# A change to a kernel

A Trainium2 kernel in raw Bass. Each change is traced through the code before it is run; then its result is given, and at the end why.

## The inputs

From the reference program:

~~~python
D_MODEL = 1024
BATCH = 1
SEQ = 512
DEPTH = 1
MEM_LEN = 256
HEAD_DIM = 64
ATTN_WIDTH = D_MODEL // 2
N_Q_HEADS = ATTN_WIDTH // HEAD_DIM
N_KV_HEADS = N_Q_HEADS // 4
Q_PER_KV = N_Q_HEADS // N_KV_HEADS
WINDOW = 128
BLOCK = 128
CONV_CH = D_MODEL // 4
CONV_WIDTH = 31
MEM_WIDTH = D_MODEL // 4
N_MEM_HEADS = MEM_WIDTH // HEAD_DIM
MIX_WIDTH = ATTN_WIDTH + CONV_CH + MEM_WIDTH
ROPE_THETA = 500000.0
ROPE_DIM = HEAD_DIM // 4
D_FF = 256 * math.ceil(8 * D_MODEL / 3 / 256)
EPS = 1e-6
Q_COLS = N_Q_HEADS * HEAD_DIM
KV_COLS = N_KV_HEADS * HEAD_DIM
GLU_COLS = 2 * CONV_CH
MQ_COLS = N_MEM_HEADS * HEAD_DIM
IN_COLS = Q_COLS + 2 * KV_COLS + GLU_COLS + MQ_COLS
SPLITS = [Q_COLS, Q_COLS + KV_COLS, Q_COLS + 2 * KV_COLS, Q_COLS + 2 * KV_COLS + GLU_COLS]
DEPTH_2 = 2
N_MIXERS = 2
N_HEADS = 16
N_KV_HEADS_2 = 4
GROUP = N_HEADS // N_KV_HEADS_2
IDX_HEADS = 8
IDX_DIM = 64
TOPK_MAX = 256
Q_BLOCK = 128
ROPE_THETA_2 = 10000.0
CONV_WIDTH_2 = 3
NORM_EPS = 1e-6
def setup_inputs(seed=0):
    out = dict(first_inputs(seed))
    for name, value in second_inputs(seed + 1).items():
        if name != "x":
            out[name + "_2"] = value
    return out
def setup_inputs(seed=0):
    import zlib
    import numpy as np
    out = dict(_drawn_inputs(seed))
    spreads = {}
    factors = {'g_q': 7.972,
     'g_k': 7.877,
     'sinks': 64.0,
     'b_dw': 3.859,
     'g_conv_ln': 2.918,
     'b_conv_ln': 8.0,
     'g_mem': 8.0,
     'g_mq': 8.0,
     'g_mk': 8.0,
     'norm1_g_2': 4.602,
     'norm2_g_2': 7.299,
     'attn_q_norm_g_2': 8.0,
     'attn_k_norm_g_2': 8.0,
     'idx_k_ln_g_2': 8.0,
     'idx_k_ln_b_2': 8.0}
    for name, (base, spread) in spreads.items():
        noise = np.random.default_rng([zlib.crc32(name.encode()), seed]).standard_normal(out[name].shape)
        drawn = base * np.exp(spread * noise) if base else spread * noise
        out[name] = __import__('jax').numpy.asarray(drawn.astype(out[name].dtype))
    for name, factor in factors.items():
        out[name] = (out[name] * factor).astype(out[name].dtype)
    return out
~~~

## The kernel

This version passes the check below. Parts that the changes do not touch are left out, as marked.

~~~python
from contextlib import ExitStack
import math
import numpy as np
import concourse.bass as bass
from concourse import mybir
ALU = mybir.AluOpType
ACT = mybir.ActivationFunctionType
F32 = mybir.dt.float32
F32R = mybir.dt.float32r
BF16 = mybir.dt.bfloat16
I32 = mybir.dt.int32
AX_X = mybir.AxisListType.X
P = 128
T = 512
D = 1024
KC = D // P
FF = 2816
FC = FF // P
M = 256
TT = T // P
MT = M // P
HD = 64
HV = HD + 1
RING = 4
LEAD = 3
WT = KC * P
DOWN_CUTS = (0, 6, 12, 17, 22)
UP_JOBS = 2 * FC
DOWN_JOBS = 4 * KC
ADA = 512
ADA_STEPS = 2 * 6 * D // ADA
ADA_PER_FFN = 8
# ... lines 33 to 62 left out
        self.sem, self.keys, self.given = sem, list(keys), 0
# ... lines 64 to 69 left out
def build(nc, A, out):
    ctx = ExitStack()
    with ctx:
        def sem(name):
            return ctx.enter_context(nc.semaphore(name))
        def keep(name, cols, dt=F32):
            return ctx.enter_context(nc.sbuf_tensor(name, [P, cols], dt))
        x = keep("x", KC * T)
        h_hi = keep("h_hi", KC * T, F32R)
        h_lo = keep("h_lo", KC * T, F32R)
        w_raw = keep("w_raw", RING * WT)
        w_hi = keep("w_hi", RING * WT, F32R)
        w_lo = keep("w_lo", RING * WT, F32R)
        tmp = keep("tmp", 4 * T)
        ssum = keep("ssum", T)
        ada_raw = keep("ada_raw", 2 * 2 * ADA)
        ada_sum = keep("ada_sum", ADA)
        ps = ctx.enter_context(nc.psum_tensor("ps", [P, 8 * T], F32))
        def stage_memory(wanted):
            with ExitStack() as s:
                return [s.enter_context(nc.sbuf_tensor(n, [P, c], dt)) for n, c, dt in wanted]
        hid_hi, hid_lo = stage_memory([("hid_hi", FC * T, F32R), ("hid_lo", FC * T, F32R)])
# ... lines 92 to 99 left out
        _, outA_lo, outA_hi = stage_memory([("under_outA", 4 * P, F32), ("outA_lo", KC * T, F32R), ("outA_hi", KC * T, F32R)])
        (matsB, _, qB, kB, vB, qi, ki, _, dmask, score, relu, pB, pTB, qnB, hsB, hrB, ropB, kraw,
         ident16B, mask16B, qscB, qnsB, osbB) = \
            stage_memory([
# ... lines 104 to 106 left out
                ("pTB", 4 * T, F32), ("qnB", 2 * T, F32), ("hsB", 2 * T, F32), ("hrB", T, F32), ("ropB", 2 * T, F32),
                ("kraw", T, F32), ("ident16B", P, BF16), ("mask16B", 2 * P, BF16), ("qscB", 64, F32), ("qnsB", 64, F32),
# ... lines 109 to 114 stand in the diff
        keep("stage_room", 2 * FC * T)
        ones = keep("ones", P)
        cols = keep("cols", NCOLS)
        modc = keep("modc", 2 * 6 * KC)
# ... lines 119 to 126 left out
        small = keep("small", 4 * 12)
        top8 = keep("top8", 8)
        shifted = keep("shifted", 8)
        qstd = keep("qstd", 8 * 8)
# ... lines 131 to 136 stand in the diff
        tab_one, tab_two, tab_sin, tab_cos = (ada_raw[:, n * T:(n + 1) * T] for n in range(4))
        def bank(n):
            return ps[:, n * T:(n + 1) * T]
        def chunk(t, k, width=T):
            return t[:, k * width:(k + 1) * width]
# ... lines 142 to 144 left out
        def f32(ap):
            return ap.bitcast(F32)
# ... lines 147 to 151 left out
        TILES_A = ["g0", "a0", "kA", "g1", "a1", "vA", "qA0", "qA1", "qA2", "qA3", "mq0", "mq1",
                   "mk0", "mk1", "mv0", "mv1"]
        TILES_B = ["ki", "wi", "qi0", "qi1", "qi2", "qi3", "vB0", "vB1", "kB0", "kB1"] + [f"qB{t}" for t in range(8)]
        first_job, at = {}, 0
# ... lines 156 to 167 left out
        w_in = [sem(f"w_in{s}") for s in range(RING)]
        w_hi_done = sem("w_hi_done")
        w_lo_done = sem("w_lo_done")
        job_done = sem("job_done")
        silu_done = sem("silu_done")
        hid_done = sem("hid_done")
        hid_hi_done = sem("hid_hi_done")
        hid_lo_done = sem("hid_lo_done")
# ... lines 176 to 206 left out
        y_lo_done = sem("y_lo_done")
        out_done = sem("out_done")
# ... lines 209 to 214 stand in the diff
        SPREAD_AT = {n: (0, 2) if n else (1, 0) for n in RAW}
        SHIFTED = range(3, 7)
        def ada_from(n):
            return 2 if n == 0 else 1
# ... lines 219 to 408 left out
        def after(eng, marks, key):
            eng.wait_ge(marks.sem, marks.value[key])
# ... lines 411 to 416 stand in the diff
            def load(first, i, step, src):
                slot, width = first % RING, src.shape[-1]
                sp.wait_ge(w_lo_done, i * step + (first + 1))
                sp.dma_start(w_raw[:, slot * WT:slot * WT + width], src).then_inc(w_in[slot], 16)
# ... lines 421 to 424 left out
            def ffn(n):
                J = first_job[f"ffn{n}"]
                if n:
                    for s in range(4):
                        up_tile(n, 0, s)
# ... lines 430 to 436 stand in the diff
                             .rearrange("a p n -> (a p) n"))
            def project(stage, count):
                J = first_job[stage]
                with sp.Fori(0, count // 4) as i:
                    for s in range(4):
                        load(J + s, i, 4, tile_of(WEIGHTS[stage], i * 4 + s))
            sp.dma_start(cols[:, :], A["cols"]).then_inc(consts_in, 16)
# ... lines 444 to 451 left out
            def swap_halves(t):
# ... lines 453 to 464 left out
                half = 8 if t in TILES_A else HD // 2
# ... lines 466 to 494 left out
        def _(pool):
# ... lines 496 to 518 left out
            def split(first):
                slot = first % RING
                pool.wait_ge(w_hi_done, first + 1)
                pool.wait_ge(w_lo_done, first + RING)
                for half in range(2):
                    at = slot * WT + half * WT // 2
                    low = pool.tensor_tensor(w_lo[:, at:at + WT // 2], w_raw[:, at:at + WT // 2],
                                             f32(w_hi[:, at:at + WT // 2]), ALU.subtract)
                low.then_inc(w_lo_done, 1)
# ... lines 528 to 608 left out
        def _(pe):
# ... lines 610 to 622 left out
            def moving(k, lo=0, width=T):
                return h_hi[:, k * T + lo:k * T + lo + width], h_lo[:, k * T + lo:k * T + lo + width]
# ... lines 625 to 640 left out
            def first_two(js, n, pairs=1):
# ... lines 642 to 649 left out
                for pair in range(pairs):
                    last = pair == pairs - 1
# ... lines 652 to 666 left out
            def ffn(n):
                J = first_job[f"ffn{n}"]
                N = 2 * n
                def up(i, first=False, normed_first=None):
                    if first:
                        first_two(J, N, RAW_PAIRS.get(N, 1))
                    if normed_first == 0:
                        pe.wait_ge(hid_done, i * 2 + (n * FC + 1))
                        take(J + 1, i)
                        for k in range(KC):
                            pe.wait_ge(h_lo_done, N * KC + k + 1)
                            for s in range(2):
                                mm = product(None, bank(s), [(weights(J + s, k), moving(k))], k == 0, k == KC - 1)
                                if k == KC - 1:
                                    mm.then_inc(job_done, 1)
                    for s in range(2 * RAW_PAIRS.get(N, 1) if first else 2 if normed_first == 0 else 0, 4):
                        if s % 2 == 0:
                            pe.wait_ge(hid_done, i * 2 + (n * FC + s // 2 + 1))
                        take(J + s, i)
# ... lines 686 to 695 stand in the diff
                        take(js, i, 8)
                        c0, c1 = DOWN_CUTS[part], DOWN_CUTS[part + 1]
                        product(None, bank(4 + tile),
                                [(weights(js, c - c0), (chunk(hid_hi, c), chunk(hid_lo, c))) for c in range(c0, c1)],
                                part == 0, part == 3).then_inc(job_done, 1)
# ... lines 701 to 709 stand in the diff
                with pe.Fori(0, KC // 4) as i:
                    for s in range(4):
# ... lines 712 to 747 left out
            def tile_job(tiles, stage, m, n_norm, between):
# ... lines 749 to 752 left out
                dest = tile_bank(t)
# ... lines 754 to 1036 left out
            def valuesB(pair):
                _, j, b = pair
# ... lines 1039 to 1066 left out
        def _(act):
            def split(first, i, step):
                slot = first % RING
                act.wait_ge(w_in[slot], i * (16 * step // RING) + 16 * (first // RING + 1))
                act.wait_ge(job_done, i * step + (first + 1))
                act.activation(chunk(w_hi, slot, WT), chunk(w_raw, slot, WT), ACT.Copy).then_inc(w_hi_done, 1)
            def lead(first, i=0, step=4):
                if first + LEAD < JOBS or step > 4:
                    split(first + LEAD, i, step)
# ... lines 1076 to 1083 left out
            def norm(n, shift):
# ... lines 1085 to 1093 left out
                if n == 0:
                    for early in range(RING, RING + 2):
                        split(RAW[n] + early, 0, 4)
                for k in range(KC):
                    act.wait_ge(normed, KC * n + k + 1)
                    if k < KC - 1:
# ... lines 1100 to 1106 stand in the diff
                        act.activation(ada_sum[:, :], ada_sum[:, :], ACT.Silu).then_inc(silu_done, 1)
            def tables(which, sign):
                after(act, g_misc, (which, "clamp"))
                act.activation(tab_sin, tab_one, ACT.Sin, scale=sign).then_inc(a_misc.at((which, "sin")), 1)
                act.activation(tab_two, tab_one, ACT.Abs).then_inc(a_misc.at((which, "abs")), 1)
                after(act, a_misc, (which, "abs"))
                act.activation(tab_cos, tab_two, ACT.Sin, bias=tiny[:, 1:2], scale=-1.0)\
                    .then_inc(a_misc.at((which, "cos")), 1)
# ... lines 1115 to 1121 stand in the diff
                                lead(J + 3, i)
                        elif not (first and s == 0):
# ... lines 1124 to 1129 stand in the diff
                            act.wait_ge(gate_scaled, n + 2 if n else u + 1)
                            if n < 2:
                                act.activation(chunk(tmp, u), chunk(tmp, u), ACT.Silu).then_inc(silu_done, 1)
                            else:
                                act.activation(chunk(tmp, u), chunk(tmp, u), ACT.Silu, bias=shift_out(2 * n, 0))\
                                    .then_inc(silu_done, 1)
                        elif s % 2 == 0:
                            act.wait_ge(job_done, i * 4 + (J + s + 1 + RING))
                            act.wait_ge(hid_done, i * 2 + (F + 1))
                            act.activation(chunk(tmp, u), bank(s), ACT.Silu).then_inc(silu_done, 1)
                        else:
# ... lines 1141 to 1156 stand in the diff
                    tables(("tabA", "tabB")[n], col(("sign_a", "sign_b")[n]))
                if n < 3:
# ... lines 1159 to 1165 stand in the diff
                J = first_job[stage]
                with act.Fori(0, KC // 4) as i:
# ... lines 1168 to 1205 left out
            def query_std(which, count):
                mine = [QUERIES[which == "B"].index(t) for t in TURNED_SQUARES if t[1] == which]
                first, last = 2 * TT * mine[0], 2 * TT * (mine[-1] + 1)
# ... lines 1209 to 1213 left out
                act.activation(qstd[:, last:count], bank(4 if which == "B" else 7)[:, last:count], ACT.Sqrt, bias=tiny[:, 0:1],
                               scale=1.0 / HD).then_inc(a_misc.at("std" + which), 1)
# ... lines 1216 to 1414 left out
        def _(dve):
            def split(first, i=0, step=4):
                slot = first % RING
                dve.wait_ge(w_hi_done, i * step + (first + 1))
                dve.tensor_tensor(chunk(w_lo, slot, WT), chunk(w_raw, slot, WT), f32(chunk(w_hi, slot, WT)),
                                  ALU.subtract).then_inc(w_lo_done, 1)
            def lead(first, i=0, step=4):
                if first + LEAD < JOBS or step > 4:
                    split(first + LEAD, i, step)
# ... lines 1424 to 1431 left out
            def update_x(r, j, b, gates, job, i, step):
                dve.wait_ge(job_done, i * step + (job + 1 + RING))
                here = x[:, bass.ds(j * T, T)]
                dve.scalar_tensor_tensor(here, bank(b), gates[:, bass.ds(j, 1)], here, ALU.mult, ALU.add)\
                    .then_inc(x_done, 1)
# ... lines 1437 to 1441 left out
            def shift_through(n, q):
                job, acc = RAW[n] + q, shift_sum(n, q)
# ... lines 1444 to 1453 left out
            def norm(n, gain, shift):
# ... lines 1455 to 1464 left out
                rstd, ring = bank(6), 3
                if n == 0:
                    ring = 2
                    dve.tensor_copy(ssum[:, :], rstd).then_inc(rstd_kept, 1)
                    dve.wait_ge(rstd_kept, 1)
                    dve.wait_ge(job_done, 2 + RING)
                    dve.tensor_tensor(ada_sum[:, :], bank(0), ssum[:, :], ALU.mult).then_inc(gate_scaled, 1)
                    dve.tensor_tensor(chunk(tmp, 2), bank(1), ssum[:, :], ALU.mult).then_inc(up_scaled, 1)
                for k in range(KC + 1):
# ... lines 1474 to 1480 stand in the diff
                        dve.wait_ge(silu_done, 1)
# ... lines 1482 to 1488 stand in the diff
                    dve.tensor_copy(ssum[:, :], rstd).then_inc(rstd_kept, 1)
                    dve.wait_ge(rstd_kept, n + 1)
                if n in SHIFTED:
                    after(dve, p_misc, f"shift{n}")
                    for s in range(2):
                        width = shift_sum(n, s).shape[-1]
# ... lines 1495 to 1500 stand in the diff
                                         col(g, 0, KC), ALU.add, ALU.mult).then_inc(d_misc.at(f"geff{n}"), 1)
            def ffn(n, gain, shift, gates, next_gain=None):
                norm(2 * n, gain, shift)
# ... lines 1504 to 1526 left out
                def ada_total(a):
                    dve.wait_ge(ada_back_in, a * 64 + 64)
                    dve.tensor_reduce(ada_four[:, :], ada_back.rearrange("p (b q) -> p q b", q=4), AX_X, ALU.add)\
                        .then_inc(ada_four_done, 1)
# ... lines 1531 to 1544 stand in the diff
                            if totals and s == 3:
                                ada_total(i + (n * ADA_PER_FFN - ada_from(n) - 1))
# ... lines 1547 to 1568 left out
                        elif s % 2:
                            dve.wait_ge(job_done, i * 4 + (J + s + 1 + RING))
                            dve.wait_ge(silu_done, i * 2 + (n * FC + u + 1))
                            dve.wait_ge(hid_lo_done, i * 2 + (n * FC + u + 1))
                            dve.tensor_tensor(chunk(tmp, 2 + u), chunk(tmp, u), bank(s), ALU.mult)\
                                .then_inc(hid_done, 1)
# ... lines 1575 to 1587 stand in the diff
                                sum_x(2 * n + 1, i * 2 + t, t)
                            if next_gain is not None:
# ... lines 1590 to 1596 stand in the diff
                    up(ada_from(n), True)
# ... lines 1598 to 1605 stand in the diff
                    gains(2 * n - 2, f"n1_{n - 1}", 6 * n - 5, 12 * n)
                    gains(2 * n - 1, f"n2_{n - 1}", 6 * n - 2, 12 * n)
# ... lines 1608 to 1614 stand in the diff
                J = first_job[stage]
                clear_sum(r)
                for i in range(KC // 4):
                    for s in range(4):
                        if stage == "outC" or i * 4 + s + LEAD >= KC:
                            if i * 4 + s + LEAD == KC:
                                dve.wait_ge(w_lo_done, J + KC + RING)
# ... lines 1622 to 1667 left out
            def pair_max(pair, qns):
                n, q = keys_of(pair), query_column(pair)
                top_, shift = small2(0, pair), small2(1, pair)
# ... lines 1671 to 1693 left out
            def keep_turned(pair, pT, width):
                X = PAIRS.index(pair)
# ... lines 1696 to 2014 left out
    for n, (gate, up, down, l) in enumerate(ffns):
# ... lines 2016 to 2053 left out
~~~

## The check

Each version is built for the chip and then run in the instruction-level simulator with its race detector on. The run must end, and the outputs must be finite and agree with the reference within bounds. A version can fail by a data race, a semaphore race, a deadlock, NaN or inf, wrong values, a read of memory that it has not written, or a refusal by the build. The simulator fills memory that was never written with NaN and refuses most reads of bytes that still belong to an earlier tile.

## Change 1, to the kernel above

~~~diff
--- before.py
+++ after.py
@@ -109,6 +109,9 @@
                 ("osbB", 4 * P, F32)])
         _, ada_turned = stage_memory([("under_turned", 42 * T, F32), ("ada_turned", ADA, F32)])
         _, raw2_hi, raw2_lo = stage_memory([("under_raw2", 28 * T, F32), ("raw2_hi", KC * T, F32R), ("raw2_lo", KC * T, F32R)])
+        _, t_hi, t_lo = stage_memory([("under_t", 6 * T, F32), ("t_hi", 8 * T, F32R), ("t_lo", 8 * T, F32R)])
+        _, hid_whole = stage_memory([("under_hid", FC * T, F32), ("hid_whole", FC * T, F32)])
+        _, t_sum, h_whole = stage_memory([("under_sums", (FC + 10) * T, F32), ("t_sum", 4 * T, F32), ("h_whole", KC * T, F32)])
         zc, _, c_sb, tap, y_hi, y_lo = stage_memory([
             ("zc", 2 * (PAD_B + T), F32), ("roomC", 508, F32), ("c_sb", 2 * T, F32), ("tap", 2 * T, F32), ("y_hi", KC * T, F32R),
             ("y_lo", KC * T, F32R)])
@@ -131,6 +134,7 @@
         qinv = keep("qinv", 8 * 8)
         wi = keep("wi", TT * 8)
         spare = keep("spare", 1)
+        shift_gap = keep("shift_gap", KC // 2)
         ada_four = keep("ada_four", ADA // P)
         ada_room = nc.dram_tensor("ada_room", (P, 4 * TT), F32).ap()
         ada_part, ada_back = wi[:, 0:4 * TT], wi[:, 4 * TT:8 * TT]
@@ -209,6 +213,19 @@
         swaps_cleared = sem("swaps_cleared")
         pos_in = sem("pos_in")
         prep = sem("prep")
+        t_sum_done = sem("t_sum_done")
+        t_hi_done = sem("t_hi_done")
+        t_lo_done = sem("t_lo_done")
+        shift_gap_done = sem("shift_gap_done")
+        w_sum_done = sem("w_sum_done")
+        first_hi_done = sem("first_hi_done")
+        first_lo_done = sem("first_lo_done")
+        third_hi_done = sem("third_hi_done")
+        third_lo_done = sem("third_lo_done")
+        part_done = sem("part_done")
+        part_kept = sem("part_kept")
+        up_sum_done = sem("up_sum_done")
+        gate_sum_done = sem("gate_sum_done")
         RAW = {n: first_job[stage] for n, stage in enumerate(("ffn0", "mixA", "ffn1", "mixB", "ffn2", "mixC", "ffn3"))}
         RAW_PAIRS = {n: 2 if n == 0 else 1 for n in RAW}
         TOTAL_AT = {n: (0, 1) if n else (0, KC - 2) for n in RAW}
@@ -411,6 +428,54 @@
         def after_nth(eng, marks, n):
             if n >= 0:
                 eng.wait_ge(marks.sem, n + 1)
+        HT = T // 2
+        HW = WT // 2
+        UNIT0 = 4
+        UNITS = FC - UNIT0
+        SEVEN = (3,)
+        PART = {"A11": 1, "A12": 2, "S2": 3, "S1": 4, "S3": 5}
+        KEPT = {"A11": 1, "S2": 2, "S1": 3, "S3": 4}
+        W_SUM = {"S3": 1, "S1": 2, "S2": 3, "S4": 4}
+        def unit_job(n, u):
+            return first_job[f"ffn{n}"] + 2 * u
+        def nth_unit(n, u):
+            return UNITS * SEVEN.index(n) + u - UNIT0
+        def half_of(n, name):
+            slot = {"A11": 0, "A12": 0, "S3": 1, "S2": 2, "S4": 2, "S1": 3, "A22": 3}[name]
+            at = ((first_job[f"ffn{n}"] + slot) % RING) * WT
+            return at + (HW if name in ("A12", "S4", "A22") else 0)
+        def raw_half(n, u, which):
+            slot = (unit_job(n, u) + which // 2) % RING
+            return w_raw[:, slot * WT + (which % 2) * HW:slot * WT + (which % 2 + 1) * HW]
+        def raw_arrived(eng, n, u, i, which):
+            job = unit_job(n, u) + which
+            eng.wait_ge(w_in[job % RING], i * 16 + 16 * (job // RING + 1))
+        def unit_bank(u, what):
+            at = (4 if u % 2 == 0 else 0) + "aebc".index(what)
+            return ps[:, at * T:at * T + HT]
+        def two_banks(at):
+            return ps[:, at * T:(at + 2) * T].rearrange("p (h t) -> p h t", h=2)[:, :, 0:HT]
+        def up_banks(u):
+            return two_banks(4 if u % 2 == 0 else 0)
+        def gate_banks(u):
+            return two_banks(6 if u % 2 == 0 else 2)
+        def gate_sum(u):
+            return chunk(tmp, u % 2)
+        def kept_part(u, name):
+            if name in ("A11", "S2"):
+                at = (u % 2) * T + (HT if name == "S2" else 0)
+            else:
+                at = 2 * T + (HT if name == "S1" else 0)
+            return tmp[:, at:at + HT]
+        def sum_room(n):
+            return ada_raw[:, 0:HW]
+        def t_place(t, k):
+            return t[:, k * WT:(k + 1) * WT]
+        def t_room(k, f=None):
+            at = (k % 2) * WT
+            return t_sum[:, at:at + WT] if f is None else t_sum[:, at + f * HT:at + (f + 1) * HT]
+        def fresh(n, k, ring):
+            return chunk(h_whole, k) if n % 2 == 0 and n // 2 in SEVEN else chunk(tmp, k % ring)
         block = ctx.enter_context(nc.Block())
         @block.sync
         def _(sp):
@@ -430,7 +495,10 @@
                 with sp.Fori(1, FC // 2) as i:
                     for s in range(4):
                         up_tile(n, i, s)
-                with sp.Fori(0, KC) as j:
+                if n in SEVEN:
+                    for s in range(8):
+                        load(J + UP_JOBS + s, 0, 4, A[f"down{n}"][s % 2, :, DOWN_CUTS[s // 2] * P:DOWN_CUTS[s // 2 + 1] * P])
+                with sp.Fori(2 if n in SEVEN else 0, KC) as j:
                     for s in range(4):
                         load(J + UP_JOBS + s, j, 4,
                              A[f"down{n}"][bass.ds(j, 1), :, DOWN_CUTS[s] * P:DOWN_CUTS[s + 1] * P]
@@ -686,10 +754,46 @@
                         ready = (lambda k: pe.wait_ge(h_lo_done, N * KC + k + 1)) if s == normed_first else None
                         product(ready, bank(s), [(weights(J + s, k), moving(k)) for k in range(KC)], True, True)\
                             .then_inc(job_done, 1)
-                def down(i):
+                def half_product(dest, name, moving_of, first, last):
+                    at = half_of(n, name)
+                    for c in range(KC // 2):
+                        cut = slice(at + c * P, at + (c + 1) * P)
+                        m_hi, m_lo = moving_of(c)
+                        pe.matmul(dest, w_hi[:, cut], m_hi, start=first and c == 0, stop=False, skip_group_check=not first)
+                        pe.matmul(dest, w_hi[:, cut], m_lo, start=False, stop=False, skip_group_check=not first)
+                        mm = pe.matmul(dest, w_lo[:, cut], m_hi, start=False, stop=c == KC // 2 - 1, skip_group_check=not first)
+                    return mm
+                def t_moving(f):
+                    return lambda k: (t_hi[:, k * WT + f * HT:k * WT + (f + 1) * HT],
+                                      t_lo[:, k * WT + f * HT:k * WT + (f + 1) * HT])
+                def h_moving(row, half):
+                    return lambda k: moving(row * (KC // 2) + k, half * HT, HT)
+                def unit(i, e):
+                    u = UNIT0 + e
+                    m, F, g = nth_unit(n, u), n * FC + u, unit_job(n, u)
+                    a, b, c = (unit_bank(u, what) for what in "abc")
+                    pe.wait_ge(hid_done, i * 2 + (F + 1))
+                    pe.wait_ge(first_lo_done, i * 2 + (m + 1))
+                    half_product(a, "A11", h_moving(0, 0), True, False).then_inc(part_done, 1)
+                    half_product(b, "A12", h_moving(1, 0), True, True).then_inc(part_done, 1)
+                    pe.wait_ge(w_lo_done, i * 4 + (g + 1 + RING))
+                    pe.wait_ge(part_kept, i * 8 + (4 * m + KEPT["A11"]))
+                    half_product(a, "S2", t_moving(1), False, False).then_inc(part_done, 1)
+                    pe.wait_ge(w_lo_done, i * 4 + (g + 2 + RING))
+                    half_product(c, "S1", t_moving(0), True, False).then_inc(part_done, 1)
+                    pe.wait_ge(third_lo_done, i * 2 + (m + 1))
+                    pe.wait_ge(part_kept, i * 8 + (4 * m + KEPT["S2"]))
+                    half_product(a, "S3", t_moving(2), False, False).then_inc(part_done, 1)
+                    pe.wait_ge(part_kept, i * 8 + (4 * m + KEPT["S1"]))
+                    half_product(c, "S4", h_moving(1, 1), False, True).then_inc(job_done, 1)
+                    pe.wait_ge(part_kept, i * 8 + (4 * m + KEPT["S3"]))
+                    half_product(a, "A22", t_moving(3), False, True).then_inc(job_done, 1)
+                def down(i, by_parts=False):
                     for s in range(8):
-                        tile, part = s // 4, s % 4
+                        tile, part = (s % 2, s // 2) if by_parts else (s // 4, s % 4)
                         js = J + UP_JOBS + s
+                        if by_parts and s == 0:
+                            pe.wait_ge(hid_done, n * FC + FC - 2 + 3)
                         pe.wait_ge(hid_lo_done, n * FC + DOWN_CUTS[part + 1] + 2)
                         if part == 0:
                             pe.wait_ge(x_done, i * 2 + (8 * (2 * n + 1) + tile - 1))
@@ -701,9 +805,17 @@
                 up(0, True, 2)
                 if n == 0:
                     up(1, False, 0)
-                with pe.Fori(2 if n == 0 else 1, FC // 2) as i:
-                    up(i)
-                with pe.Fori(0, KC // 2) as i:
+                if n in SEVEN:
+                    up(1)
+                    pe.wait_ge(t_lo_done, KC // 2 * (SEVEN.index(n) + 1))
+                    with pe.Fori(0, UNITS // 2) as i:
+                        for e in range(2):
+                            unit(i, e)
+                    down(0, True)
+                else:
+                    with pe.Fori(2 if n == 0 else 1, FC // 2) as i:
+                        up(i)
+                with pe.Fori(1 if n in SEVEN else 0, KC // 2) as i:
                     down(i)
             def project(stage, r, ready_sem, ready, hi, lo):
                 J = first_job[stage]
@@ -1100,7 +1212,7 @@
                         act.wait_ge(raw_read, (KC - 1) * n + k + 1)
                     else:
                         act.wait_ge(job_done, RAW[n] + 2 * RAW_PAIRS[n] + RING)
-                    act.activation(chunk(h_hi, k), chunk(tmp, k % (2 if n == 0 else 3)), ACT.Identity, bias=shift[:, k:k + 1])\
+                    act.activation(chunk(h_hi, k), fresh(n, k, 2 if n == 0 else 3), ACT.Identity, bias=shift[:, k:k + 1])\
                         .then_inc(h_hi_done, 1)
                     if n == 0 and k == 1:
                         act.wait_ge(gate_scaled, 1)
@@ -1115,7 +1227,7 @@
             def ffn(n, shift, next_gain=None):
                 norm(2 * n, shift)
                 J = first_job[f"ffn{n}"]
-                def up(i, first=False):
+                def up(i, first=False, others=False):
                     for s in range(4):
                         if first and n == 0:
                             if s == 0:
@@ -1124,6 +1236,8 @@
                             lead(J + s, i)
                         u = s // 2
                         F = n * FC + u
+                        if others and s >= 2:
+                            t_high(s - 2)
                         if first and s == 0 and n == 0:
                             pass
                         elif first and s % 2 == 0 and u < RAW_PAIRS.get(2 * n, 0):
@@ -1141,16 +1255,117 @@
                             act.wait_ge(hid_done, i * 2 + (F + 3))
                             act.activation(hid_hi[:, bass.ds(i * (2 * T) + u * T, T)], chunk(tmp, 2 + u), ACT.Copy)\
                                 .then_inc(hid_hi_done, 1)
-                def down(i, last):
+                def hidden_high(u, i=0):
+                    act.wait_ge(hid_done, i * 2 + (n * FC + u + 3))
+                    act.activation(hid_hi[:, bass.ds(i * (2 * T) + u * T, T)],
+                                   (hid_whole if u >= UNIT0 else tmp)[:, (u if u >= UNIT0 else 2 + u % 2) * T:
+                                                                      (u + 1 if u >= UNIT0 else 3 + u % 2) * T], ACT.Copy)\
+                        .then_inc(hid_hi_done, 1)
+                def gate_silu(u):
+                    act.wait_ge(job_done, unit_job(n, u) + 1 + RING)
+                    act.wait_ge(hid_done, n * FC + u + 1)
+                    act.activation(chunk(tmp, u % 2), bank(2 * (u % 2)), ACT.Silu).then_inc(silu_done, 1)
+                def t_high(k):
+                    act.wait_ge(t_sum_done, 4 * (KC // 2 * SEVEN.index(n) + k + 1))
+                    act.activation(t_place(t_hi, k), t_room(k), ACT.Copy, scale=-1.0).then_inc(t_hi_done, 1)
+                def first_high_of(u, i, e):
+                    raw_arrived(act, n, u, i, 0)
+                    if u == UNIT0 and e is None:
+                        act.wait_ge(job_done, unit_job(n, u) + 1)
+                    else:
+                        act.wait_ge(part_done, i * 10 + (5 * nth_unit(n, u - 1) + PART["A12"]))
+                    at = half_of(n, "A11")
+                    act.activation(w_hi[:, at:at + WT], w_raw[:, (unit_job(n, u) % RING) * WT:(unit_job(n, u) % RING + 1) * WT],
+                                   ACT.Copy).then_inc(first_hi_done, 1)
+                def third_high_of(u, i, e):
+                    act.wait_ge(w_sum_done, i * 8 + (4 * nth_unit(n, u) + W_SUM["S3"]))
+                    if u == UNIT0 and e is None:
+                        act.wait_ge(job_done, unit_job(n, u) + 2)
+                    else:
+                        act.wait_ge(part_done, i * 10 + (5 * nth_unit(n, u - 1) + PART["S3"]))
+                    at = half_of(n, "S3")
+                    act.activation(w_hi[:, at:at + HW], sum_room(n), ACT.Copy).then_inc(third_hi_done, 1)
+                def second_high_of(u, i, which):
+                    act.wait_ge(w_sum_done, i * 8 + (4 * nth_unit(n, u) + W_SUM[("S4", "S1")[which]]))
+                    act.wait_ge(job_done, i * 4 + (unit_job(n, u - 1) + 1 + which + RING))
+                    at, slot = half_of(n, ("S2", "S1")[which]), (unit_job(n, u) + which) % RING
+                    act.activation(w_hi[:, at:at + WT], w_raw[:, slot * WT:(slot + 1) * WT], ACT.Copy).then_inc(w_hi_done, 1)
+                def keep_part(i, u, name):
+                    m = nth_unit(n, u)
+                    act.wait_ge(part_done, i * 10 + (5 * m + PART[name]))
+                    if name == "A11":
+                        act.wait_ge(hid_done, i * 2 + (n * FC + u + 1))
+                    if name == "S1":
+                        act.wait_ge(hid_done, i * 2 + (n * FC + u + 2))
+                    act.activation(kept_part(u, name), unit_bank(u, "c" if name == "S1" else "a"), ACT.Copy)\
+                        .then_inc(part_kept, 1)
+                def unit(i, e, last=False):
+                    u = UNIT0 + e
+                    v = u + 1
+                    keep_part(i, u, "A11")
+                    if last:
+                        hidden_high(UNIT0)
+                        early_down(0)
+                    else:
+                        first_high_of(v, i, e)
+                    keep_part(i, u, "S2")
+                    keep_part(i, u, "S1")
+                    keep_part(i, u, "S3")
+                    if last:
+                        early_down(1)
+                        early_down(2)
+                    else:
+                        third_high_of(v, i, e)
+                        second_high_of(v, i, 0)
+                    act.wait_ge(gate_sum_done, i * 2 + (nth_unit(n, u) + 1))
+                    act.activation(gate_sum(u), gate_sum(u), ACT.Silu).then_inc(silu_done, 1)
+                    if not last:
+                        second_high_of(v, i, 1)
+                def early_down(s):
+                    job, m = J + UP_JOBS + s, nth_unit(n, FC - 1)
+                    slot = job % RING
+                    act.wait_ge(w_in[slot], 16 * (job // RING + 1))
+                    if s < 2:
+                        act.wait_ge(part_done, 5 * m + PART[("A12", "S3")[s]])
+                    else:
+                        act.wait_ge(job_done, job + 1)
+                    act.activation(chunk(w_hi, slot, WT), chunk(w_raw, slot, WT), ACT.Copy).then_inc(w_hi_done, 1)
+                def units():
+                    up(0, True, others=True)
+                    lead(J + 4)
+                    t_high(2)
+                    gate_silu(2)
+                    t_high(3)
+                    first_high_of(UNIT0, 0, None)
+                    hidden_high(2)
+                    third_high_of(UNIT0, 0, None)
+                    gate_silu(3)
+                    second_high_of(UNIT0, 0, 0)
+                    hidden_high(3)
+                    second_high_of(UNIT0, 0, 1)
+                    with act.Fori(0, UNITS // 2 - 1) as i:
+                        for e in range(2):
+                            unit(i, e)
+                    unit(UNITS // 2 - 1, 0)
+                    unit(UNITS // 2 - 1, 1, last=True)
+                def down(i, last, by_parts=False):
                     for s in range(8):
                         if not (last and s >= 8 - LEAD):
                             split(J + UP_JOBS + s + LEAD, i, 8)
+                        if by_parts and s < 4:
+                            for u in range(UNIT0 + 1 if s == 0 else UNIT0 + 2 + 4 * s, UNIT0 + 6 + 4 * s):
+                                if (s, u) == (0, UNIT0 + 1):
+                                    act.wait_ge(job_done, J + UP_JOBS + RING)
+                                hidden_high(u)
                         if s % 4 == 3 and n < 3:
                             square_x(2 * n + 1, i * 2 + s // 4, s // 4)
                             raw_high(i * 2 + s // 4, next_gain)
-                up(0, True)
-                with act.Fori(1, FC // 2) as i:
-                    up(i)
+                if n in SEVEN:
+                    units()
+                else:
+                    up(0, True)
+                    with act.Fori(1, FC // 2) as i:
+                        up(i)
                 if n in (1, 2):
                     after(act, d_misc, f"geff{2 * n - 1}")
                 if n < 2:
@@ -1159,7 +1374,8 @@
                     with act.Fori(0, KC // 2) as i:
                         down(i, False)
                 else:
-                    with act.Fori(0, KC // 2 - 1) as i:
+                    down(0, False, by_parts=True)
+                    with act.Fori(1, KC // 2 - 1) as i:
                         down(i, False)
                     down(KC // 2 - 1, True)
             def project(stage, r, next_gain):
@@ -1474,7 +1690,7 @@
                     if k < KC:
                         if k >= ring:
                             dve.wait_ge(h_lo_done, KC * n + k - ring + 1)
-                        dve.scalar_tensor_tensor(chunk(tmp, k % ring), chunk(x, k), gain[:, k:k + 1], rstd,
+                        dve.scalar_tensor_tensor(fresh(n, k, ring), chunk(x, k), gain[:, k:k + 1], rstd,
                                                  ALU.mult, ALU.mult).then_inc(normed, 1)
                     if n == 0 and k == 3:
                         dve.wait_ge(up_scaled, 1)
@@ -1482,7 +1698,7 @@
                         dve.tensor_tensor(chunk(tmp, 2), ada_sum[:, :], chunk(tmp, 2), ALU.mult).then_inc(hid_done, 1)
                     if k:
                         dve.wait_ge(h_hi_done, KC * n + k)
-                        dve.scalar_tensor_tensor(chunk(h_lo, k - 1), chunk(tmp, (k - 1) % ring), shift[:, k - 1:k],
+                        dve.scalar_tensor_tensor(chunk(h_lo, k - 1), fresh(n, k - 1, ring), shift[:, k - 1:k],
                                                  f32(chunk(h_hi, k - 1)), ALU.add, ALU.subtract)\
                             .then_inc(h_lo_done, 1)
                 if n:
@@ -1495,6 +1711,10 @@
                         copied = dve.tensor_copy(shift_out(n, s)[0:width, :],
                                                  bank(7)[0:width, 8 + 2 * (n - 3) + s:9 + 2 * (n - 3) + s])
                     copied.then_inc(d_misc.at(f"shift{n}"), 1)
+                if n % 2 == 0 and n // 2 in SEVEN:
+                    dve.tensor_tensor(shift_gap[:, :], shift[:, 0:KC // 2], shift[:, KC // 2:KC], ALU.subtract)\
+                        .then_inc(shift_gap_done, 1)
+                    dve.wait_ge(shift_gap_done, SEVEN.index(n // 2) + 1)
             def gains(n, g, scale_at, need):
                 dve.wait_ge(ada_done, need + 1)
                 dve.scalar_tensor_tensor(geff[:, n * KC:(n + 1) * KC], modc[:, scale_at * KC:(scale_at + 1) * KC], 1.0,
@@ -1531,14 +1751,20 @@
                     dve.wait_ge(ada_four_done, a + 1)
                     dve.tensor_tensor(modc[:, bass.ds(a * 4, 4)], ada_four[:, :],
                                       cols[:, bass.ds(a * 4 + COLS["ada_b"][0], 4)], ALU.add).then_inc(ada_done, 1)
-                def up(i, modulation, first=False, totals=False):
+                def up(i, modulation, first=False, totals=False, others=False):
                     for s in range(4):
+                        if others and s == 2:
+                            t_sums(0)
                         if first and n == 0:
                             if s == 0:
                                 lead(J + 3, i)
                         elif not (first and s == 0):
                             lead(J + s, i)
                         u = s // 2
+                        if others and s >= 2:
+                            t_low(s - 2)
+                            if s == 2:
+                                t_sums(1)
                         if modulation:
                             for k in range(2 * s, 2 * s + 2):
                                 modulate(i + (n * ADA_PER_FFN - ada_from(n)), k)
@@ -1575,13 +1801,130 @@
                             hidden_low(i, u)
                     if modulation:
                         ada_partial(i + (n * ADA_PER_FFN - ada_from(n)))
-                def down(i, last):
+                def t_sums(k):
+                    first, near, far = 4 * (KC // 2 * SEVEN.index(n) + k), chunk(h_whole, k), chunk(h_whole, k + KC // 2)
+                    low, up_shift = slice(0, HT), shift[:, k + KC // 2:k + KC // 2 + 1]
+                    high = slice(HT, T)
+                    dve.tensor_tensor(t_room(k, 0), near[:, high], near[:, low], ALU.subtract).then_inc(t_sum_done, 1)
+                    dve.scalar_tensor_tensor(t_room(k, 2), near[:, high], shift_gap[:, k:k + 1], far[:, high],
+                                             ALU.add, ALU.subtract).then_inc(t_sum_done, 1)
+                    dve.wait_ge(t_sum_done, first + 1)
+                    dve.scalar_tensor_tensor(t_room(k, 1), far[:, high], up_shift, t_room(k, 0),
+                                             ALU.add, ALU.subtract).then_inc(t_sum_done, 1)
+                    dve.wait_ge(t_sum_done, first + 3)
+                    dve.scalar_tensor_tensor(t_room(k, 3), far[:, low], up_shift, t_room(k, 1),
+                                             ALU.add, ALU.subtract).then_inc(t_sum_done, 1)
+                def t_low(k):
+                    dve.wait_ge(t_hi_done, KC // 2 * SEVEN.index(n) + k + 1)
+                    dve.scalar_tensor_tensor(t_place(t_lo, k), t_room(k), -1.0, f32(t_place(t_hi, k)),
+                                             ALU.mult, ALU.subtract).then_inc(t_lo_done, 1)
+                def third_sum(u, i):
+                    raw_arrived(dve, n, u, i, 0)
+                    raw_arrived(dve, n, u, i, 1)
+                    dve.tensor_tensor(sum_room(n), raw_half(n, u, 0), raw_half(n, u, 2), ALU.add).then_inc(w_sum_done, 1)
+                def first_sum(u, i):
+                    dve.wait_ge(w_sum_done, i * 8 + (4 * nth_unit(n, u) + W_SUM["S3"]))
+                    dve.tensor_tensor(raw_half(n, u, 2), raw_half(n, u, 2), raw_half(n, u, 3), ALU.add).then_inc(w_sum_done, 1)
+                def second_sum(u, i):
+                    dve.wait_ge(first_lo_done, i * 2 + (nth_unit(n, u) + 1))
+                    dve.wait_ge(w_sum_done, i * 8 + (4 * nth_unit(n, u) + W_SUM["S1"]))
+                    dve.tensor_tensor(raw_half(n, u, 0), raw_half(n, u, 0), raw_half(n, u, 2), ALU.add).then_inc(w_sum_done, 1)
+                def fourth_sum(u, i):
+                    dve.wait_ge(w_sum_done, i * 8 + (4 * nth_unit(n, u) + W_SUM["S2"]))
+                    dve.tensor_tensor(raw_half(n, u, 1), raw_half(n, u, 1), raw_half(n, u, 0), ALU.add).then_inc(w_sum_done, 1)
+                def first_low_of(u, i):
+                    at, slot = half_of(n, "A11"), unit_job(n, u) % RING
+                    dve.wait_ge(first_hi_done, i * 2 + (nth_unit(n, u) + 1))
+                    dve.tensor_tensor(w_lo[:, at:at + WT], chunk(w_raw, slot, WT), f32(w_hi[:, at:at + WT]),
+                                      ALU.subtract).then_inc(first_lo_done, 1)
+                def third_low_of(u, i):
+                    at = half_of(n, "S3")
+                    dve.wait_ge(third_hi_done, i * 2 + (nth_unit(n, u) + 1))
+                    dve.tensor_tensor(w_lo[:, at:at + HW], sum_room(n), f32(w_hi[:, at:at + HW]),
+                                      ALU.subtract).then_inc(third_lo_done, 1)
+                def second_low_of(u, i, which):
+                    at, slot = half_of(n, ("S2", "S1")[which]), (unit_job(n, u) + which) % RING
+                    dve.wait_ge(w_hi_done, i * 4 + (unit_job(n, u) + which + 1))
+                    dve.tensor_tensor(w_lo[:, at:at + WT], chunk(w_raw, slot, WT), f32(w_hi[:, at:at + WT]),
+                                      ALU.subtract).then_inc(w_lo_done, 1)
+                def up_and_gate(u):
+                    dve.wait_ge(job_done, unit_job(n, u) + 2 + RING)
+                    dve.wait_ge(silu_done, n * FC + u + 1)
+                    dve.wait_ge(hid_lo_done, n * FC + u + 1)
+                    dve.tensor_tensor(chunk(tmp, 2 + u % 2), chunk(tmp, u % 2), bank(2 * (u % 2) + 1), ALU.mult)\
+                        .then_inc(hid_done, 1)
+                def whole_low(u):
+                    dve.wait_ge(hid_hi_done, n * FC + u + 1)
+                    here = chunk(hid_whole if u >= UNIT0 else tmp, u if u >= UNIT0 else 2 + u % 2)
+                    dve.tensor_tensor(chunk(hid_lo, u), here, f32(chunk(hid_hi, u)), ALU.subtract).then_inc(hid_lo_done, 1)
+                def unit(i, e, last=False):
+                    u = UNIT0 + e
+                    v, m = u + 1, nth_unit(n, u)
+                    if last:
+                        whole_low(UNIT0)
+                        split(J + UP_JOBS)
+                    else:
+                        third_sum(v, i)
+                        first_sum(v, i)
+                        first_low_of(v, i)
+                        second_sum(v, i)
+                        fourth_sum(v, i)
+                    dve.wait_ge(part_kept, i * 8 + (4 * m + KEPT["S3"]))
+                    dve.tensor_tensor(unit_bank(u, "e"), kept_part(u, "S3"), kept_part(u, "S1"), ALU.add).then_inc(up_sum_done, 1)
+                    if last:
+                        split(J + UP_JOBS + 1)
+                    else:
+                        third_low_of(v, i)
+                    dve.wait_ge(job_done, i * 4 + (unit_job(n, u) + 1 + RING))
+                    both = gate_sum(u).rearrange("p (h t) -> p h t", h=2)
+                    dve.tensor_tensor(both, both, gate_banks(u), ALU.add).then_inc(gate_sum_done, 1)
+                    if last:
+                        split(J + UP_JOBS + 2)
+                    else:
+                        second_low_of(v, i, 0)
+                    dve.wait_ge(job_done, i * 4 + (unit_job(n, u) + 2 + RING))
+                    dve.wait_ge(silu_done, i * 2 + (n * FC + u + 1))
+                    dve.wait_ge(up_sum_done, i * 2 + (m + 1))
+                    dve.scalar_tensor_tensor(hid_whole[:, bass.ds(i * (2 * T) + u * T, T)].rearrange("p (h t) -> p h t", h=2),
+                                             up_banks(u), -1.0, both, ALU.mult, ALU.mult).then_inc(hid_done, 1)
+                    if not last:
+                        second_low_of(v, i, 1)
+                def units():
+                    up(0, False, True, others=True)
+                    t_sums(2)
+                    lead(J + 4)
+                    t_low(2)
+                    t_sums(3)
+                    up_and_gate(2)
+                    whole_low(2)
+                    t_low(3)
+                    third_sum(UNIT0, 0)
+                    first_sum(UNIT0, 0)
+                    first_low_of(UNIT0, 0)
+                    second_sum(UNIT0, 0)
+                    fourth_sum(UNIT0, 0)
+                    third_low_of(UNIT0, 0)
+                    second_low_of(UNIT0, 0, 0)
+                    up_and_gate(3)
+                    whole_low(3)
+                    second_low_of(UNIT0, 0, 1)
+                    with dve.Fori(0, UNITS // 2 - 1) as i:
+                        for e in range(2):
+                            unit(i, e)
+                    unit(UNITS // 2 - 1, 0)
+                    unit(UNITS // 2 - 1, 1, last=True)
+                def down(i, last, by_parts=False):
                     for s in range(8):
                         if last and n in (1, 2) and 8 - LEAD <= s < 10 - LEAD:
                             shift_through(2 * n + 1, s - (8 - LEAD))
                         if not (last and (n != 2 and s >= 8 - LEAD or s == 7)):
                             split(J + UP_JOBS + s + LEAD, i, 8)
-                        if s % 4 == 3:
+                        if by_parts and s < 4:
+                            for u in range(UNIT0 + 1 if s == 0 else UNIT0 + 2 + 4 * s, UNIT0 + 6 + 4 * s):
+                                whole_low(u)
+                        if by_parts and s >= 6:
+                            update_x(2 * n + 1, s - 6, s - 2, gates, J + UP_JOBS + s, 0, 8)
+                        if s % 4 == 3 and not by_parts:
                             t = s // 4
                             update_x(2 * n + 1, i * 2 + t, 4 + t, gates, J + UP_JOBS + s, i, 8)
                             if n < 3:
@@ -1590,7 +1933,10 @@
                                 raw_low(2 * n + 1, i * 2 + t, next_gain)
                         if last and n == 2 and s == 7:
                             split(J + UP_JOBS + s + LEAD, i, 8)
-                up(0, False, True)
+                if n in SEVEN:
+                    units()
+                else:
+                    up(0, False, True)
                 if n == 0:
                     up(1, False)
                 if n < 3:
@@ -1598,8 +1944,8 @@
                     with dve.Fori(ada_from(n) + 1, ada_from(n) + ADA_PER_FFN) as i:
                         up(i, True, totals=True)
                     dve.wait_ge(ada_part_done, (n + 1) * ADA_PER_FFN)
-                with dve.Fori(ada_from(n) + ADA_PER_FFN if n < 3 else 1, FC // 2) as i:
-                    up(i, False)
+                    with dve.Fori(ada_from(n) + ADA_PER_FFN, FC // 2) as i:
+                        up(i, False)
                 if n < 3:
                     ada_total((n + 1) * ADA_PER_FFN - 1)
                 if n in (1, 2):
@@ -1608,7 +1954,9 @@
                     after(dve, d_misc, f"geff{2 * n - 1}")
                 if n < 3:
                     clear_sum(2 * n + 1)
-                with dve.Fori(0, KC // 2 - 1) as i:
+                if n in SEVEN:
+                    down(0, False, by_parts=True)
+                with dve.Fori(1 if n in SEVEN else 0, KC // 2 - 1) as i:
                     down(i, False)
                 down(KC // 2 - 1, True)
             def project(stage, r, gates, next_gain):
~~~

### Trace

1. The diff, hunk by hunk.
 - Stage memory: `t_hi`/`t_lo` at 6T–14T and 14T–22T, `hid_whole` at 22T–44T, `t_sum` at 32T–36T, `h_whole` at 36T–44T.
 - `shift_gap`, four columns.
 - Thirteen semaphores.
 - Helpers for halves of `w_raw`/`w_hi`, banks, `tmp` and `ada_raw`.
 - sync: the first eight down loads of ffn3 ordered by part.
 - PE: `half_product`, `unit`, `down(by_parts)`.
 - ACT and DVE: `fresh`, `t_high`/`t_low`, weight sums, `units`, `down(by_parts)`.
 - Loop bounds for n = 3 only.

2. Algebra. With B rows the K halves and B columns the T halves, `t_room` 0..3 holds T1 = B12−B11, T2 = B22−T1, B12−B22 and B21−T2. `shift_gap` supplies near shift minus far shift, so slot 2 is right. ACT's `scale=-1.0` gives −T1, −T2, B22−B12, T2−B21. Weight sums: S3 = A11+A21, S1 = A21+A22, S2 = A11+S1, S4 = A12+S2. These are, up to sign, Winograd's sums with the second row (up) negated.
 - Bank a runs A11·B11, then U2, U3, and ends as −C21.
 - c is P5 + S4·B22, and b is A12·B21.
 - `both` = [P1, U2] + [b, c] = [C11, C12].
 - e = U3+P5 = −C22.
 
 The final `up_banks(u), -1.0, both` restores the sign. The values agree.

3. Do weight halves land where PE reads them? `second_high_of(...,0)` copies raw halves 0 and 1 (S2, S4) into slot 2. `which=1` copies S1 and A22 into slot 3. Slot 0 takes A11 and A12, and slot 1's first half takes S3. `half_of` names the same places. Even units have raw slots J, J+1 mod 4, odd units the other two. Agrees.

4. Raw overwrites.
 - `second_sum` overwrites half 0, which ACT and `first_low_of` read. It waits `first_lo_done` m+1, which follows `first_hi_done`.
 - `fourth_sum` comes after it.
 - `first_sum` waits W_SUM S3 before overwriting half 2.
 - Increments are issued third, first, second, fourth = 1, 2, 3, 4, matching `W_SUM`.
 - A reload of a slot waits `w_lo_done` of the job four earlier. That is `second_low_of`, the last reader of that raw slot.
 - `sum_room` is rewritten by the next `third_sum` only after `third_low_of`, which followed ACT's read; DVE's own read there is covered by its wait on `silu_done` before that `third_sum` (for unit 4, by the wait on `hid_hi_done` in `whole_low(3)`).

5. Weight slot reuse.
 - Slot 0 for v waits part 5m+2 (A12 done), and slot 1 waits 5m+5 (S3 done).
 - Slots 2 and 3 wait jobs g+1+RING and g+2+RING of u, which S4 and A22 increment.
 - First unit: `job_done` J+9 means job J+4, the last user of slot 0, is done. J+10 covers slot 1. unit 3's jobs J+6 and J+7 cover slots 2 and 3.
 - Middle trip i=4, e=1: m=1, so part values are 40+5+k, which is 5·9+k for actual m=9. Correct.
 - Last: i=8, e=1 gives m=17, and `early_down` uses 5·17+k. Correct.

6. PSUM. Even units use banks 4–7, odd units 0–3.
 - PE waits `hid_done` F+1. The offset (u finished = F+3) makes that unit u−2 finished. Unit 4 follows u=2, whose norm already left banks 6 and 7. Unit 5 follows u=3 (banks 2, 3).
 - Could ACT read a while PE writes it? A11 to S2 waits KEPT 1, S2 to S3 waits KEPT 2, S3 to A22 waits KEPT 4. Bank c waits KEPT 3 before S4. Bank e is written only by DVE.
 - DVE reads b, c after S4 and a, e after A22. No bank pair is left unordered.
 - The Trainium skill's PSUM page says a matmul without `first_mm` accumulates where the bit is set and that engine reads leave bits alone. Each bank holds one group, so continuing a after a read is sound. Each DVE instruction has at most one PSUM tensor input.

7. `tmp`. Kept A11 and U2 go into chunk u%2 after hid u−2. Kept S3 and S1 occupy the two halves of chunk 2, and `hid_done` F+2 (u−1) comes first. For u=4 this waits u=3 finished. Is `whole_low(2)`, which reads chunk 2, earlier? It precedes `up_and_gate(3)` in the DVE stream, whose queue the skill calls strict FIFO, and that instruction's operands wait on later events besides. Before it, DVE passes through `third_low_of`, which waits on ACT's `third_high_of`, and that waited for `third_sum`, which DVE issued after `whole_low(2)`, so the read is finished.

8. Aliases in the stage room.
 - `hid_whole` chunk u is the same bytes as `hid_lo` chunk u, and `whole_low` is an exact in-place subtraction.
 - `t_hi`/`t_lo` cover `hid_hi` chunks 6–21. Before the last PE read of t, only chunks 0–4 are written. `hidden_high(5)` first waits `job_done` J+UP_JOBS+RING, all up jobs done.
 - `t_sum` is chunks 10–13 of `hid_whole` and `h_whole` chunks 14–21. Their first hidden writes come after all t sums and `t_low`.
 - `h_whole` also overlaps `raw2_lo` (36T–44T), whose users are left out. For every n, ACT's norm waits `raw_read` before overwriting `h_hi`; nothing printed places norm 6's raw in `raw2`. No printed conflict.
 - Sizes: 22+22, 32+4+8 and 6+8+8 T fit 44T. `shift_gap` adds 16 bytes.

9. t pipeline and start-up.
 - `t_sum_done` goes 1, 2, 3, 4 as T1, slot 2, T2, slot 3. The waits first+1 and first+3 match.
 - Room 0 is reused by `t_sums(2)` after `t_low(0)`, room 1 by `t_sums(3)` after `t_low(1)`.
 - Could ACT and DVE cross? ACT runs t_high(2), silu 2, t_high(3), first_high, hidden_high(2). DVE runs sums 2, low 2, sums 3, up_and_gate(2), whole_low(2), low 3, the weight sums. Each wait points to an entry already reachable. `third_sum(4)` needs loads J+8 and J+9, released by lows J+4 and J+5.

10. Steady cycle.
 - ACT in unit u: keep A11, first_high(v), keep S2, S1, S3, third_high, second_high 0, silu, second_high 1.
 - DVE: sums and first_low(v), e, third_low, gate add, second_low 0, product, second_low 1.
 - Second_high 0 needs S4 of PE, which needs KEPT S1; silu follows the gate add; A22 needs KEPT S3. No cycle.
 - In the last unit `early_down(0)` waits A12, `(1)` waits S3, `(2)` waits job J+42. DVE's three splits follow in the same order.

11. Down by parts. sync sends tile s%2, part s//2, as PE takes.
 - Hidden chunks at s=0..3 are 5–9, 10–13, 14–17, 18–21, ahead of cuts 6, 12, 17, 22. ACT's split at s=3 waits job J+46, needing chunks up to 11, already given. At s=5, job J+48 needs up to 16, given at s=2. At s=7, J+50 needs all 22, given at s=3.
 - Banks 4 and 5 wait unit 20 finished (n·FC+23). x_done waits are 55 and 56, both met before.
 - `update_x` at s=6 and 7 uses jobs J+50, J+51 and banks 4, 5. Next trips start at i=1 on PE, ACT and DVE, and at j=2 on sync. Totals match.

12. Forecast: no fault follows from the printed lines, so a pass is expected. The riskiest new access is the late `hid_hi` write over `t_hi`/`t_lo`, closed by `act.wait_ge(job_done, J + UP_JOBS + RING)`. The remaining doubt is the unseen use of `raw2_lo` under `h_whole`, and unseen checks on the split matmul groups.

Verdict before the run: it passes the check (chance of passing: 80 in 100).

### Result

The version passed the check. It also gave the right result on a Trainium2 chip.

## Why change 1 passed

A near version deadlocked:

~~~text
DeadlockException: Deadlock detected!
simulate(): machine quiescent with 29 timeline(s) still parked — deadlock:
  core 0 I-13098: parked on SemWait { wait: SyncWait { sync_type: semaphore, id: 110, ant_name: Some("w_in0"), wait_mode: sem_ge_reg, wait_value: None, wait_reg: Some("DVE_tmp_13095") }, receive_overhead_ns: 11 }
  core 0 I-13406: parked on SemWait { wait: SyncWait { sync_type: semaphore, id: 96, ant_name: Some("barrier_Pool_Activation_PE_DVE_SP_gather"), wait_mode: sem_ge_imm, wait_value: Some(4), wait_reg: None }, receive_overhead_ns: 8 }
[cut]
~~~

From that version to this one:

~~~diff
--- before.py
+++ after.py
@@ -1270,5 +1270,5 @@
                     act.activation(t_place(t_hi, k), t_room(k), ACT.Copy, scale=-1.0).then_inc(t_hi_done, 1)
                 def first_high_of(u, i, e):
-                    raw_arrived(act, n, u, i * 2, 0)
+                    raw_arrived(act, n, u, i, 0)
                     if u == UNIT0 and e is None:
                         act.wait_ge(job_done, unit_job(n, u) + 1)
@@ -1820,6 +1820,6 @@
                                              ALU.mult, ALU.subtract).then_inc(t_lo_done, 1)
                 def third_sum(u, i):
-                    raw_arrived(dve, n, u, i * 2, 0)
-                    raw_arrived(dve, n, u, i * 2, 1)
+                    raw_arrived(dve, n, u, i, 0)
+                    raw_arrived(dve, n, u, i, 1)
                     dve.tensor_tensor(sum_room(n), raw_half(n, u, 0), raw_half(n, u, 2), ALU.add).then_inc(w_sum_done, 1)
                 def first_sum(u, i):
~~~

One place that is easy to break is the arrival count inside the runtime loops. One trip of `unit` covers two units, which is four weight jobs: one per ring slot. Each `load` adds 16 to its `w_in[slot]`, so a slot's count rises by 16 per trip. `eng.wait_ge(w_in[job % RING], i * 16 + 16 * (job // RING + 1))` matches that only if it is handed `i` itself, as `raw_arrived(dve, n, u, i, 0)` does.

The near version passed `i * 2`, so the wait rose by 32 per trip. At i=0 both forms agree. At i=1, e=0, unit 5 has job g=J+10. The right wait asks for job g+4; the near one asks for g+8. The load of g+8 waits `w_lo_done` for job g+4, which `second_low_of` gives only later in the same DVE stream. DVE therefore waits for a load that waits for DVE.

The message fits: DVE is parked on `w_in0` with a register-held value, so the wait lies inside a `Fori`. The exact instruction is likely the first `third_sum(v, i)` of trip 1, at its first `raw_arrived`: that wait is already unmet, so the slot of job J+10 must be slot 0. `first_high_of` had the same fault.

The rule comes from the code: a wait's step per trip must equal the increments per trip.

The trace in hindsight. The forecast was right. The outcome rests mainly on steps 2 to 7, 10 and 11, whose values, slots, banks and counts recount correctly. The point that the near version exposes was hardly tested: step 9 covers only the first arrival ("`third_sum(4)` needs loads J+8 and J+9"), and step 10 says "No cycle" without working out `w_in` for a middle trip. With 16 per trip, the count holds there. Step 8 rested on left-out lines for `raw2_lo` under `h_whole`; the check met no conflict there. The doubt over checks on the split matmul groups is settled too: this version passed the check, and the chip run gave the right result.

To carry over. When a wait on a ring slot's load moves into a runtime loop, compute its threshold at i=1 and compare its rise per trip with that slot's increments per trip; a threshold one ring round too far can wait on a load that needs the waiting engine's own later release.
